# A change to a kernel

A Trainium2 kernel in raw Bass. Each change is traced through the code before it is run; then its result is given, and at the end why.

## The inputs

From the reference program:

~~~python
D_MODEL = 1024
BATCH = 1
SEQ = 512
DEPTH = 1
MEM_LEN = 256
A_HEADS = 4
A_QK_DIM = 64
A_V_DIM = 2 * A_QK_DIM
B_HEADS = 4
B_HEAD_DIM = 64
DILATED_PATTERNS = ((128, 1), (512, 4), (2048, 16))
DILATED_BLK = 128
C_HEADS = 4
C_HEAD_DIM = 64
IDX_HEADS = 8
IDX_DIM = 64
TOPK_MAX = 256
IN_SPLITS = (
    A_HEADS * 2 * A_QK_DIM,
    A_HEADS * 2 * A_QK_DIM,
    A_HEADS * A_V_DIM,
    B_HEADS * B_HEAD_DIM,
    B_HEADS * B_HEAD_DIM,
    B_HEADS * B_HEAD_DIM,
    C_HEADS * C_HEAD_DIM,
    C_HEADS * C_HEAD_DIM,
    C_HEADS * C_HEAD_DIM,
    IDX_HEADS * IDX_DIM,
    IDX_DIM,
    IDX_HEADS,
)
N_IN = 3656
MIX_WIDTH = A_HEADS * A_V_DIM + B_HEADS * B_HEAD_DIM + C_HEADS * C_HEAD_DIM
REL_BUCKETS = 32
REL_MAX_DIST = 2048
N_BIAS_HEADS = A_HEADS + B_HEADS + C_HEADS
MEM_HEADS = 4
MEM_HEAD_DIM = D_MODEL // MEM_HEADS
D_FF = 2816
CONV_WIDTH = 3
Q_BLK = 128
EPS = 1e-6
NEG = -1e30
DEPTH_2 = 2
RMS_EPS = 1e-6
MACARON_WEIGHT = 0.5
N_ODD = DEPTH_2 // 2
def setup_inputs(seed=0):
    out = dict(first_inputs(seed))
    for name, value in second_inputs(seed + 1).items():
        if name != "x":
            out[name + "_2"] = value
    return out
def setup_inputs(seed=0):
    import zlib
    import numpy as np
    out = dict(_drawn_inputs(seed))
    spreads = {}
    factors = {'lam_q1': 8.0,
     'norm_mem': 3.576,
     'pool_scale_2': 3.64,
     'mla_q_norm_g_2': 8.0,
     'mla_kv_norm_g_2': 8.0}
    for name, (base, spread) in spreads.items():
        noise = np.random.default_rng([zlib.crc32(name.encode()), seed]).standard_normal(out[name].shape)
        drawn = base * np.exp(spread * noise) if base else spread * noise
        out[name] = __import__('jax').numpy.asarray(drawn.astype(out[name].dtype))
    for name, factor in factors.items():
        out[name] = (out[name] * factor).astype(out[name].dtype)
    return out
~~~

## The kernel

This version passes the check below. Parts that the changes do not touch are left out, as marked.

~~~python
import math
from contextlib import ExitStack
import numpy as np
import concourse.bass as bass
from concourse import mybir
F32 = mybir.dt.float32
F32R = mybir.dt.float32r
ALU = mybir.AluOpType
ACT = mybir.ActivationFunctionType
AX_X = mybir.AxisListType.X
P = 128
D = 1024
DC = D // P
T = 512
QT = T // P
M = 256
# ... lines 17 to 29 left out
STREAM = [
    ("mixer", 32), ("mixer_out", 8), ("memory_kv", 16), ("memory_q", 8), ("memory_out", 8),
    ("conv_up", 2 * FC), ("conv_down", 3 * DC),
    ("ffn0_up", 2 * FC), ("ffn0_down", 3 * DC), ("pool_hyena", 16), ("pool_hyena_out", 8),
    ("ffn1_up", 2 * FC), ("ffn1_down", 3 * DC), ("ffn2_up", 2 * FC), ("ffn2_down", 3 * DC),
    ("mla_down", 4), ("mla_heads", 8), ("mla_out", 8), ("ffn3_up", 2 * FC), ("ffn3_down", 3 * DC),
]
PACKS, PACK_BASE = 0, {}
for _name, _n in STREAM:
    PACK_BASE[_name] = PACKS
    PACKS += _n
AHEAD = 3
OUTPUTS = [
    ("mixer", 32), ("mixer_out", 8), ("memory_kv", 16), ("memory_q", 8), ("memory_out", 8),
    ("conv_up", 2 * FC), ("conv_down", 8), ("ffn0_up", 2 * FC), ("ffn0_down", 8), ("pool_hyena", 16),
    ("pool_hyena_out", 8), ("ffn1_up", 2 * FC), ("ffn1_down", 8), ("ffn2_up", 2 * FC),
    ("ffn2_down", 8), ("mla_down", 4), ("mla_out", 8), ("ffn3_up", 2 * FC), ("ffn3_down", 8),
]
OUT_BASE, _o = {}, 0
for _name, _n in OUTPUTS:
    OUT_BASE[_name] = _o
    _o += _n
COLS = {}
_c = 0
for _name, _n in [
    ("norm_mix", 8), ("norm_mem", 8), ("norm_memkv", 8), ("norm_ffn", 8), ("norm_final", 8),
    ("norm_g", 48), ("final_norm_g", 8), ("subln", 1), ("q_norm", 2), ("kv_norm", 1), ("pool_scale", 4),
    ("conv_w", 3 * 2 * FC), ("conv_b", 2 * FC), ("hyena_w", 36), ("hyena_b", 12),
    ("filter_b", 3), ("filter_freq", 3), ("neg_time", 4), ("dft_weight", 1), ("nyquist", 4),
]:
    COLS[_name] = _c
    _c += _n
N_COLS = _c
COLS_OF_SET = [COLS["norm_mix"], COLS["norm_mem"], COLS["norm_ffn"], N_COLS] + \
    [COLS["norm_g"] + 8 * _n for _n in range(1, 6)] + [COLS["final_norm_g"]]
AQ, AK, BQ, BK, CQ, CK, IQ, IK, IW, AV, BV, CV = 0, 4, 8, 10, 12, 14, 16, 20, 21, 22, 26, 28
N_MIXER = 30
MIX_ORDER = [IQ, IQ + 1, IQ + 2, IQ + 3, IK, IW] + list(range(AV, N_MIXER)) + list(range(AQ, IQ)) + [30, 31]
MIX_VALUES = 6
IDX_FROM = 7
BIAS_FROM = 3
TURN_FROM = 19
TOP_FROM = 12
def top_rounds(n):
    return range(8 * (n - TOP_FROM) // 3, 8 * (n + 1 - TOP_FROM) // 3) if n >= TOP_FROM else range(0)
def value(i, step, const):
    return const if i is None else i * step + const
def every_other(t):
    at = 2 * P * (t % 2) + t // 2
    return slice(at, at + 2 * P - 1, 2)
MLA_ORDER = (2, 0, 1, 3)
# ... lines 81 to 86 stand in the diff
class Order:
    def __init__(self, engine, sem):
        self.engine, self.sem, self.n, self.i, self.per = engine, sem, 0, None, 0
    def __call__(self, ins):
        ins.then_inc(self.sem, 1)
        self.n += 1
        self.engine.wait_ge(self.sem, value(self.i, self.per, self.n))
    def loop(self, i, per):
        self.i, self.per, self.begin = i, per, self.n
    def end(self, times):
        assert self.n - self.begin == self.per, (self.n - self.begin, self.per)
        self.n, self.i = self.begin + times * self.per, None
def build_program(nc, A, out):
    ctx = ExitStack()
    def sem(name):
        return ctx.enter_context(nc.semaphore(name))
    def region(start):
        place = {"at": start}
        def put(name, shape, dt=F32):
            n = 4
            for s in shape[1:]:
                n *= s
            n = (n + 31) // 32 * 32
            t = nc.alloc_sbuf_tensor_at(name, shape, dt, offset=place["at"])
            place["at"] += n
            return t
        return put, place
    start = (nc.sbuf_base + 63) // 64 * 64
# ... lines 115 to 121 left out
    rstd = put("rstd", [P, T])
# ... lines 123 to 173 left out
    mem = put("mem", [P, DC, M])
    mem_hi = put("mem_hi", [P, DC, M], F32R)
    mem_lo = put("mem_lo", [P, DC, M], F32R)
    mem_sq = nc.alloc_sbuf_tensor_at("mem_sq", [P, DC, M], F32, offset=m2["at"])
    memv_f = put("memv_f", [P, DC, M])
    mem_k = put("mem_k", [P, DC, M])
    mem_v = put("mem_v", [P, 2, D])
    mem_q = put("mem_q", [P, DC, T])
    rstd_mem = put("rstd_mem", [P, M])
# ... lines 183 to 186 left out
    mprobs = put("mprobs", [P, 4, M])
# ... lines 188 to 291 left out
    ps = ctx.enter_context(nc.psum_tensor("ps", [P, 8, T], F32))
# ... lines 293 to 297 left out
    packs_used = sem("packs_used")
    outs_done = sem("outs_done")
# ... lines 300 to 303 left out
    chunk_ready = sem("chunk_ready")
# ... lines 305 to 345 left out
    mem_rooted = sem("mem_rooted")
# ... lines 347 to 350 left out
    memv_stored = sem("memv_stored")
# ... lines 352 to 436 left out
        def before(self, u):
            return max([0] + [v + 1 for v in range(u) if set(self.slots(v)) & set(self.slots(u))])
        def turned_at(self, s):
            return [u for u in range(self.units) if u + self.lag(u) == s]
        def heads_at(self, s, later):
            return [u // 4 for u in self.turned_at(s - later) if u % 4 == 3]
        def steps(self, later):
            return range(self.units + self.lag(self.units - 1) + later)
        def exps_before(self, u):
            return sum(self.maps(v) for v in range(u))
    att1 = Attend("mixer", 48, 1, lambda u: 2 if u < 16 else 1,
                  lambda u: [2 * (u % 2), 2 * (u % 2) + 1] if u < 16 else [u % 4],
                  lambda u: [2 * (u % 3), 2 * (u % 3) + 1] if u < 16 else [(u + 4) % 6], lambda u: 3)
    att2 = Attend("memory", 16, 2, lambda u: 1, lambda u: [(0, 1, STAT)[u % 3]], lambda u: [u % 4], lambda u: 3)
    def query_parts(n):
        source = raw[:, n % 2, :]
        slot = n % 4
        plain = source.rearrange("p (qh c x) -> p c qh x", c=2, x=P)[:, :, :, 0:64]
        parts = [(lambda w: w[:, slot, 0:4 * P].rearrange("p (c qh x) -> p c qh x", c=2, x=64), plain)]
        for side in range(2):
            for c in range(2):
                at = 4 * P + 2 * P * side + P * c
                turned = source.rearrange("p (q h c x) -> p c h q x", q=2, c=2, x=P)[:, c, :, :, 64 + 32 * side:96 + 32 * side]
                parts.append((lambda w, at=at: w[:, slot, at:at + P].rearrange("p (h q x) -> p h q x", h=2, q=2), turned))
        return parts
    block = ctx.enter_context(nc.Block())
    LIN = (lin_hi, lin_lo)
    @block.sync
# ... lines 465 to 474 stand in the diff
        def load(n, i):
            m = value(i, 4, n)
            if i is not None or n >= 2:
                sp.wait_ge(low_split, value(i, 4, n - 1))
            sp.dma_start(raw[:, n % 2, :], A["packs"][bass.ds(m, 1), :, :].rearrange("a p f -> p (a f)")
                         if i is not None else A["packs"][pack_at(n)]).then_inc(raw_arrived[n % 2], 16)
        load_x(0)
# ... lines 482 to 490 stand in the diff
            load(n, None)
        with sp.Fori(hyena // 4 - 4, mla // 4 - 8) as i:
            for n in range(32, 36):
                load(n, i)
        for n in range(mla, mla + 4):
            load(n, None)
        def load_heads(n, packs, columns):
            sp.wait_ge(low_split, n - 1)
            sp.dma_start(raw[:, n % 2, :].rearrange("p (s c) -> p s c", s=len(packs)),
                         A["packs"][heads + packs[0]:heads + packs[-1] + 1, :, columns].rearrange("s p c -> p s c")
                         ).then_inc(raw_arrived[n % 2], 16)
        heads = PACK_BASE["mla_heads"]
        load_heads(heads, range(8), slice(4 * P, 5 * P))
        load_heads(heads + 1, range(8), slice(5 * P, 6 * P))
        for g in range(4):
            load_heads(heads + 2 + g, range(2 * g, 2 * g + 2), slice(0, 4 * P))
        for n in (heads + 6, heads + 7):
            load(n, None)
        with sp.Fori(heads // 4 - 6, PACKS // 4 - 8) as i:
            for n in range(32, 36):
                load(n, i)
        for n in range(PACKS, PACKS + AHEAD):
            load(n, None)
        sp.wait_ge(stored, 16 * DC)
    @block.gpsimd
    def _(pool):
        def split_low(n, i):
            pool.wait_ge(high_split, value(i, 4, n + 1))
            pool.tensor_tensor(wlo[:, n % 4, :], raw[:, n % 2, :], whi[:, n % 4, :].bitcast(F32),
                               ALU.subtract).then_inc(low_split, 1)
        mixer_packs = PACK_BASE["mixer_out"]
        with pool.Fori(0, mixer_packs // 4) as i:
            for n in range(4):
                split_low(n, i)
        for n in range(mixer_packs, mixer_packs + AHEAD):
# ... lines 526 to 531 left out
        queries = PACK_BASE["mla_heads"] + 2
        times, rest = divmod(queries - mixer_packs - AHEAD, 4)
        with pool.Fori(0, times) as i:
            for n in range(4):
                split_low(mixer_packs + AHEAD + n, i)
# ... lines 537 to 544 left out
        times, rest = divmod(PACKS + AHEAD - queries - 4, 4)
        with pool.Fori(0, times) as i:
            for n in range(4):
                split_low(queries + 4 + n, i)
        for n in range(PACKS + AHEAD - rest, PACKS + AHEAD):
            split_low(n, None)
    @block.tensor
    def _(pe):
        def wait_bank(phase, i, step, j):
            n = OUT_BASE[phase] + j - 3
            if i is not None or n > 0:
                pe.wait_ge(outs_done, value(i, step, n))
        def pack(phase, i, per_body, j, target, rhs, chunk0=0, chunks=8, total=8, ready=None):
            hi, lo = rhs
            m = PACK_BASE[phase] + j
            pe.wait_ge(low_split, value(i, per_body, m + 1))
            for b in range(chunks):
                k = chunk0 + b
                if ready is not None:
                    pe.wait_ge(ready[0], ready[1] + k + 1)
                wh = whi[:, j % 4, b * P:(b + 1) * P]
                wl = wlo[:, j % 4, b * P:(b + 1) * P]
                pe.matmul(target, wh, hi[:, k, :], start=(k == 0), stop=False)
                pe.matmul(target, wh, lo[:, k, :], start=False, stop=False)
                mm = pe.matmul(target, wl, hi[:, k, :], start=False, stop=(k == total - 1))
            mm.then_inc(packs_used, 1)
        def stats(s):
            pe.wait_ge(squares_summed, 8 * (s + 1))
            if s:
                pe.wait_ge(root_ready, s)
            if s == 3:
                pe.wait_ge(both_sums, 1)
                pe.matmul(ps[:, 6, :], ones[:, :], sumsq[:, :], start=True, stop=True).then_inc(final_sums, 1)
            source = gained_sq if s == 3 else sumsq
            pe.matmul(ps[:, STAT, :], ones[:, :], source[:, :], start=True, stop=True).then_inc(stats_ready, 1)
        def project(phase, outputs, rhs, ready, s=None, n=T):
            for j in range(4):
                wait_bank(phase, None, 4, j)
                pack(phase, None, 4, j, ps[:, j, 0:n], rhs, ready=ready if j == 0 else None)
                if j == 0 and s is not None:
                    stats(s)
            if outputs > 4:
                with pe.Fori(1, outputs // 4) as i:
                    for j in range(4):
                        wait_bank(phase, i, 4, j)
                        pack(phase, i, 4, j, ps[:, j, 0:n], rhs)
        def project_out(phase, rhs, ready, packs_each=1, total=8):
            with pe.Fori(0, 2) as i:
                for j in range(4):
                    wait_bank(phase, i, 4, j)
                    for c in range(packs_each):
                        pack(phase, i, 4 * packs_each, packs_each * j + c, ps[:, j, :], rhs, chunk0=8 * c,
                             chunks=min(8, total - 8 * c), total=total, ready=ready if j == 0 else None)
# ... lines 598 to 618 left out
        def mixer_between(n):
            if n == IDX_FROM - 1:
                pe.wait_ge(outs_done, 6)
# ... lines 622 to 636 left out
            if 0 <= v < 8:
                pe.wait_ge(outs_done, MIX_VALUES + v + 1)
# ... lines 639 to 647 left out
        for n in range(N_MIXER):
            wait_bank("mixer", None, 4, n)
            pack("mixer", None, 4, n, ps[:, n % 4, :], LIN, ready=(chunk_ready, 0) if n == 0 else None)
            if n == 0:
                stats(0)
            mixer_between(n)
        for n in range(N_MIXER, 32):
            pe.wait_ge(low_split, n + 1)
            pe.wait_ge(packs_used, n)
            pe.sem_inc(packs_used, 1)
        pe.wait_ge(outs_done, 32)
# ... lines 659 to 676 left out
        def mixer_product(hd):
            pe.wait_ge(att1.turned_stored, 4 * (hd + 1))
            if hd:
                pe.wait_ge(att1.head_stored, hd)
            for j in range(QT):
                if hd < 4:
                    v, target = proj[:, AV + hd, j * P:(j + 1) * P], ps[:, 6, j * P:T]
                else:
                    h = hd % 4
                    tile = (BV if hd < 8 else CV) + h // 2
                    r = 64 * (h % 2)
                    v, target = proj[:, tile, j * P + r:j * P + r + 64], ps[r:r + 64, 6, j * P:T]
                mm = pe.matmul(target, v, probs_t[:, hd % 2, j, j * P:T], start=(j == 0), stop=(j == QT - 1))
            mm.then_inc(att1.head_done, 1)
        def mixer_extra(s):
            h = s - DIFF_SUMS
            if 0 <= h < HEADS:
                pe.wait_ge(diff_squares, h + 1)
                if h:
                    pe.wait_ge(diff_sums_read, h)
                pe.matmul(ps[:, STAT, :], ones[:, :], diff_sq[:, h, :], start=True, stop=True).then_inc(diff_sums, 1)
        attend(att1, mixer_scores, lambda u: (probs[att1.slots(u)[0]], u % 4 + 1), mixer_product, extra=mixer_extra)
        pe.wait_ge(att1.head_stored, 12)
        pe.wait_ge(diff_done, HEADS)
        project_out("mixer_out", (o_hi, o_lo), None)
        pe.wait_ge(mem_squares, 1)
        pe.wait_ge(root_ready, 1)
        for k in range(DC):
# ... lines 705 to 713 stand in the diff
            for c in range(2):
                for t in range(2):
                    mm = pe.transpose(ps[:, 4 + g % 2, t * M + c * P:t * M + (c + 1) * P],
                                      memv_f[:, 2 * g + c, t * P:(t + 1) * P], ident[:, :])
            mm.then_inc(memv_turned, 1)
        pe.wait_ge(outs_done, OUT_BASE["memory_out"])
        pe.wait_ge(memv_stored, 4)
        def memory_scores(u):
            h, qt = u // 4, u % 4
            if att2.bank_before(u):
                pe.wait_ge(att2.exp_ready, att2.bank_before(u))
            for c in range(2):
                mm = pe.matmul(ps[:, att2.banks(u)[0], 0:M], mem_q[:, 2 * h + c, qt * P:(qt + 1) * P], mem_k[:, 2 * h + c, :],
                               start=(c == 0), stop=(c == 1))
            mm.then_inc(att2.scores_ready, 1)
        def memory_product(h):
            pe.wait_ge(att2.turned_stored, 4 * (h + 1))
            for c in range(2):
                if h:
                    pe.wait_ge(out_ready, 2 * h - 1 + c)
                for j in range(2):
                    mm = pe.matmul(ps[:, 2 + c, :], mem_v[:, j, (2 * h + c) * P:(2 * h + c + 1) * P],
                                   mprobs_t[:, h % 2, j, :], start=(j == 0), stop=(j == 1))
                mm.then_inc(att2.head_done, 1)
        attend(att2, memory_scores, lambda u: (mprobs[:, u % 4, :], 2), memory_product)
        project_out("memory_out", (o2_hi, o2_lo), (out_ready, 0))
        def filter_layer(l):
            if l == 0:
# ... lines 742 to 747 left out
        def feed_forward(name, s, hidden_base, layer=None):
            project(name + "_up", 2 * FC, LIN, (chunk_ready, 8 * s), s=s)
# ... lines 750 to 757 left out
        pe.wait_ge(outs_done, OUT_BASE["pool_hyena"])
# ... lines 759 to 803 left out
        for j in range(4):
            wait_bank("pool_hyena", None, 4, j)
            pack("pool_hyena", None, 4, j, ps[:, j, :], LIN, ready=(chunk_ready, 32) if j == 0 else None)
            if j == 0:
                pe.wait_ge(spec_taken, 8)
                stats(4)
        with pe.Fori(1, 4) as i:
            for j in range(4):
                wait_bank("pool_hyena", i, 4, j)
                pack("pool_hyena", i, 4, j, ps[:, j, :], LIN)
# ... lines 814 to 828 left out
        def inverse(o, h):
            bank = 6 - 4 * h
            for ft in range(2):
                pe.wait_ge(y_ready, 4 * o + 2 * h + ft + 1)
                for part, wave in enumerate((cos_i, sin_i)):
                    first, last = ft == 0 and part == 0, ft == 1 and part == 1
                    for i in range(4):
                        target = ps[:, bank + i // 2, 256 * (i % 2):256 * (i % 2) + 256]
                        if o == 0:
                            odd, at = i // 2, 256 * (i % 2) + i // 2
                            mm = pe.matmul(target, wave[:, ft, at:at + 2 * P - 1:2], y_all[:, h, ft, part, odd, :],
                                           start=(first and i % 2 == 0), stop=(last and i % 2 == 1), skip_group_check=True)
                        else:
                            tile, odd = i // 2, i % 2
                            mm = pe.matmul(target, y_all[:, h, ft, part, odd, tile * P:(tile + 1) * P], wave[:, ft, odd:T:2],
                                           start=(first and i % 2 == 0), stop=(last and i % 2 == 1), skip_group_check=True)
# ... lines 845 to 854 left out
        pe.wait_ge(outs_done, OUT_BASE["pool_hyena_out"])
# ... lines 856 to 877 left out
        for j in range(4):
            wait_bank("mla_down", None, 4, j)
            pack("mla_down", None, 4, j, ps[:, j, :], LIN, ready=(chunk_ready, 56) if j == 0 else None)
            if j == 0:
                stats(7)
# ... lines 883 to 889 left out
        pe.wait_ge(outs_done, OUT_BASE["mla_out"])
        def three(target, weights, act, first=True, last=True, used=False):
            (wh, wl), (hi, lo) = weights, act
            mm = pe.matmul(target, wh, hi, start=first, stop=False)
            if used:
                mm.then_inc(packs_used, 1)
            pe.matmul(target, wh, lo, start=False, stop=False)
            return pe.matmul(target, wl, hi, start=False, stop=last)
# ... lines 898 to 903 left out
        heads = PACK_BASE["mla_heads"]
# ... lines 905 to 910 left out
        for n in range(8, 16):
            t, half = n % 8 // 2, n % 2
            target = up_bank(n)
            hi, lo = latent(2, slice(t * P, (t + 1) * P))
            wh, wl = [w[:, 1, half * T:(half + 1) * T] for w in (whi, wlo)]
            mm = pe.matmul(target, hi, wh, start=True, stop=False)
            if n == 8:
                mm.then_inc(packs_used, 1)
            pe.matmul(target, lo, wh, start=False, stop=False)
            pe.matmul(target, hi, wl, start=False, stop=True).then_inc(up_ready, 1)
        def up_block(m, target, blocks, used=False):
            for c in range(2):
                weights = [w[:, m % 4, blocks[c] * P:(blocks[c] + 1) * P] for w in (whi, wlo)]
                mm = three(target, weights, latent(c), c == 0, c == 1, used and c == 0)
# ... lines 925 to 936 left out
        def latent_scores(s):
# ... lines 938 to 941 left out
            for p in range(2):
# ... lines 943 to 948 left out
                if s == 0 and p == 0:
                    mm.then_inc(packs_used, 1)
# ... lines 951 to 975 left out
        for s in range(LAT_STEPS + 5):
            if s < LAT_STEPS:
                latent_scores(s)
            if s in (1, 2):
                pe.wait_ge(low_split, heads + 6 + s)
                pe.sem_inc(packs_used, 1)
# ... lines 982 to 991 left out
        stats(9)
    @block.scalar
    def _(act):
        order = Order(act, act_order)
        def split_high(n, i=None, per=4):
            act.wait_ge(raw_arrived[n % 2], value(i, 8 * per, 16 * (n // 2 + 1)))
            if i is not None or n >= 4:
                act.wait_ge(packs_used, value(i, per, n - 3))
            act.activation(whi[:, n % 4, :], raw[:, n % 2, :], ACT.Copy).then_inc(high_split, 1)
        def split_only(phase, packs):
            base = PACK_BASE[phase] + AHEAD
            with act.Fori(0, packs // 4) as i:
                for j in range(4):
                    split_high(base + j, i)
        def chunk(s, d, i, ready):
            c = 8 * s + d
            row = bass.ds(value(i, 4, d), 1)
            act.wait_ge(ready[0], value(i, 4, ready[1] + d + 1))
# ... lines 1010 to 1012 left out
            if s == 3:
                act.activation(gained_squares[:, d % 2, :], x[:, row, :].rearrange("p a t -> p (a t)"), ACT.Square,
                               scale=cols[:, bass.ds(value(i, 4, COLS["norm_final"] + d), 1)]).then_inc(gained_squared, 1)
            act.wait_ge(gain_applied, value(i, 4, c + 1))
            act.activation(lin_hi[:, row, :].rearrange("p a t -> p (a t)"), gained[:, d % 2, :], ACT.Copy).then_inc(chunk_high, 1)
        def root(s):
            act.wait_ge(stats_ready, s + 1)
            act.activation(rstd[:, :], ps[:, STAT, :], ACT.Sqrt, scale=1.0 / D,
                           bias=eps2_c if s == 3 else eps_c).then_inc(root_ready, 1)
            if s == 3:
                act.wait_ge(final_sums, 1)
                act.activation(scratch[:, 0, :], ps[:, 6, :], ACT.Sqrt, scale=1.0 / D, bias=eps_c).then_inc(final_rooted, 1)
        def project(phase, packs, s):
            base = PACK_BASE[phase] + AHEAD
            split_high(base)
            root(s)
            for j in range(1, 4):
                split_high(base + j)
            if packs > 4:
                with act.Fori(1, packs // 4) as i:
                    for j in range(4):
                        split_high(base + j, i)
        def residual(phase, s, packs_each=1):
            base = PACK_BASE[phase] + AHEAD
            with act.Fori(0, 2) as i:
                for j in range(4):
                    for c in range(packs_each):
                        split_high(base + packs_each * j + c, i, 4 * packs_each)
                    chunk(s, j, i, (outs_done, OUT_BASE[phase]))
# ... lines 1042 to 1052 left out
        def feed_forward(n, name, s, conv=False, layer=None):
            base, outs = PACK_BASE[name + "_up"] + AHEAD, OUT_BASE[name + "_up"]
            def up_step(i, g, first=False):
                split_high(base + 2 * g, i)
                if first:
                    root(s)
                split_high(base + 2 * g + 1, i)
                f = value(i, 2, g)
                if conv:
                    for side in range(2):
                        act.wait_ge(outs_done, value(i, 4, outs + 2 * g + 1 + side))
# ... lines 1064 to 1066 left out
                        act.activation(conved[:, 2 * g + side, :], padded[:, side, 2:2 + T], ACT.Identity,
                                       scale=cols[:, bass.ds(tile + (COLS["conv_w"] + 2 * 2 * FC), 1)],
                                       bias=cols[:, bass.ds(tile + COLS["conv_b"], 1)]).then_inc(conv_begun, 1)
                    act.wait_ge(conv_gate, value(i, 2, g + 1))
                    g_buf, h_buf = conved[:, 2 * g, :], conved[:, 2 * g + 1, :]
                else:
                    act.wait_ge(outs_done, value(i, 4, outs + 2 * g + 1))
# ... lines 1074 to 1076 left out
                act.activation(act_hi[:, bass.ds(f, 1), :].rearrange("p a t -> p (a t)"), h_buf, ACT.Copy).then_inc(hidden_high, 1)
            up_step(None, 0, first=True)
            up_step(None, 1)
            with act.Fori(1, FC // 2) as i:
# ... lines 1081 to 1094 left out
        for d in range(DC):
            chunk(0, d, None, (x_arrived[d // 2], 15 - d))
            if d in (1, 5, 7):
                split_high((d - 1) // 2 - d // 5)
        def load_table(hd):
            src = bass.AP(bias_scratch.tensor, hd * P * WIDTH + P - 1, [[WIDTH - 1, P], [1, T]])
            act.dma_start(table[:, hd % 2, :], src).then_inc(table_arrived[hd % 2], 16)
        for n in range(32):
            split_high(AHEAD + n)
            if n == 0:
                root(0)
# ... lines 1106 to 1129 left out
        def attend(A_, exps, store_to, outs, extra=None):
            for s in A_.steps(4):
                for u in A_.turned_at(s):
# ... lines 1133 to 1135 left out
                    target, blocks = store_to(u)
                    act.activation(target, ps[:, 4 + u % 2, 0:blocks * P].rearrange("p (b q) -> p b q", q=P),
# ... lines 1138 to 1155 left out
            if hd < 4:
                act.activation(diff_out[:, hd, :], ps[:, 6, :], ACT.Copy).then_inc(att1.head_stored, 1)
            else:
                r, chunk_ = 64 * (hd % 2), 4 + (hd - 4) // 2
                act.activation(o_hi[r:r + 64, chunk_, :], ps[r:r + 64, 6, :], ACT.Copy).then_inc(out_high, 1)
        def mixer_extra(s):
            h = s - DIFF_SUMS + 2
            if 0 <= h < HEADS:
                act.wait_ge(att1.head_stored, HEADS)
                act.activation(diff_sq[:, h, :], diff_out[:, h, :], ACT.Square).then_inc(diff_squares, 1)
            if s == DIFF_SCALED - 2:
                act.wait_ge(diff_sums_read, HEADS)
                order(act.activation(diff_root[:, :, :], diff_root[:, :, :], ACT.Ln))
            h = s - DIFF_SCALED + 1
            if 0 <= h < HEADS:
                act.activation(diff_root[:, h, :], diff_root[:, h, :], ACT.Exp, scale=-0.5).then_inc(diff_rooted, 1)
            h = s - DIFF_SCALED - 1
            if 0 <= h < HEADS:
                act.wait_ge(diff_scaled, h + 1)
                act.activation(o_hi[:, h, :], diff_out[:, h, :], ACT.Copy).then_inc(diff_high, 1)
        act.wait_ge(idx_added, 24)
        attend(att1, mixer_exps, lambda u: (probs_t[:, (u // 4) % 2, 0:u % 4 + 1, (u % 4) * P:(u % 4 + 1) * P], u % 4 + 1),
               mixer_outs, extra=mixer_extra)
        act.dma_start(mem[:, :, :], A["mem_t"]).then_inc(mem_arrived, 16)
        act.wait_ge(mem_arrived, 16)
        act.activation(mem_sq[:, :, :], mem[:, :, :], ACT.Square).then_inc(mem_squares, 1)
        act.wait_ge(mem_gained, DC)
        act.activation(mem_hi[:, :, :], mem[:, :, :], ACT.Copy).then_inc(mem_high, 1)
# ... lines 1184 to 1191 stand in the diff
                           ACT.Copy).then_inc(memv_stored, 1)
        def plain_exps(A_, buf, n):
            def exps(u):
                bank, b = A_.banks(u)[0], u % 4
                act.wait_ge(A_.max_ready, u + 1)
                if A_.before(u):
                    act.wait_ge(A_.turned, A_.before(u))
                act.activation(buf[:, b, :], ps[:, bank, 0:n], ACT.Exp, bias=negmax[:, b:b + 1],
                               accum_out=expsum[:, b:b + 1]).then_inc(A_.exp_ready, 1)
            return exps
        def memory_outs(h):
            for c in range(2):
                act.wait_ge(att2.head_done, 2 * h + c + 1)
                act.activation(o2_hi[:, 2 * h + c, :], ps[:, 2 + c, :], ACT.Copy).then_inc(out_high, 1)
        attend(att2, plain_exps(att2, mprobs, M),
               lambda u: (mprobs_t[:, (u // 4) % 2, :, (u % 4) * P:(u % 4 + 1) * P], 2), memory_outs)
        residual("memory_out", 2)
        for buf, name in [(zpos[:, :], "zpos"), (fw[0:33, 0, :], "fw1"), (fw[:, 1, :], "fw2"), (fw[:, 2, :], "fw3")]:
            act.dma_start(buf, A[name]).then_inc(mlp_arrived, 16)
        for half in range(2):
            for odd in range(2):
                act.dma_start(time_rows[64 * half:64 * (half + 1), 4 * odd:4 * odd + 4],
                              A["cols"][odd::2, COLS["neg_time"]:COLS["neg_time"] + 4]).then_inc(times_arrived, 16)
        feed_forward(0, "conv", 2, conv=True, layer=0)
        filter_layer(1)
        feed_forward(1, "ffn0", 3, layer=2)
        for wave, name in ((cos_f, "dcos"), (sin_f, "dsin")):
            for half in range(2):
# ... lines 1220 to 1259 left out
        base, outs = PACK_BASE["pool_hyena"] + AHEAD, OUT_BASE["pool_hyena"]
        n = 0
        for j in range(16):
            split_high(base + j)
            if j == 0:
                root(4)
# ... lines 1266 to 1270 left out
            if part != 2:
                at = HY_ORDER[j] - 4
                act.wait_ge(outs_done, outs + j + 1)
# ... lines 1274 to 1276 left out
        def turned_store(target, n0, bank):
            for c in range(4):
                act.wait_ge(hy_turned, n0 + c + 1)
                act.activation(target[:, :, c * P:(c + 1) * P], ps[:, bank + c, :].rearrange("p (t c) -> p t c", c=P),
# ... lines 1281 to 1313 left out
        base, outs, heads = PACK_BASE["mla_down"] + AHEAD, OUT_BASE["mla_down"], PACK_BASE["mla_heads"]
        def latent_square(j):
            k = MLA_ORDER[j]
            act.wait_ge(outs_done, outs + j + 1)
# ... lines 1318 to 1325 left out
        def split_queries(n):
            act.wait_ge(raw_arrived[n % 2], 16 * (n // 2 + 1))
            act.wait_ge(packs_used, n - 3)
# ... lines 1329 to 1332 left out
        split_high(base)
        root(7)
        split_high(heads)
        latent_square(0)
        split_high(heads + 1)
# ... lines 1338 to 1345 left out
        def up_store(n, target):
            act.wait_ge(up_ready, n + 1)
            act.activation(target, ps[:, n % 4, :], ACT.Copy).then_inc(up_stored, 1)
        for n in range(24):
# ... lines 1350 to 1357 left out
            elif n in (18, 20):
                split_high(heads + 6 + (n - 18) // 2)
# ... lines 1360 to 1377 left out
        for s in range(LAT_STEPS + 5):
# ... lines 1379 to 1392 left out
            if s in (1, 2, 3):
                split_high(PACK_BASE["mla_out"] + s - 1)
        residual("mla_out", 8)
        feed_forward(4, "ffn3", 8)
        root(9)
# ... lines 1398 to 1401 left out
    def _(dve):
        order = Order(dve, dve_order)
        def chunk(s, d, i, ready):
            c = 8 * s + d
            row = bass.ds(value(i, 4, d), 1)
            dve.wait_ge(ready[0], value(i, 4, ready[1] + d + 1))
            dve.tensor_scalar(gained[:, d % 2, :], x[:, row, :].rearrange("p a t -> p (a t)"),
                              cols[:, bass.ds(value(i, 4, COLS_OF_SET[s] + d), 1)], None, ALU.mult).then_inc(gain_applied, 1)
            dve.wait_ge(chunk_high, value(i, 4, c + 1))
            dve.tensor_tensor(lin_lo[:, row, :].rearrange("p a t -> p (a t)"), gained[:, d % 2, :],
                              lin_hi[:, row, :].rearrange("p a t -> p (a t)").bitcast(F32), ALU.subtract).then_inc(chunk_ready, 1)
# ... lines 1413 to 1419 left out
        def norm(s):
            dve.wait_ge(root_ready, s + 1)
            order(dve.reciprocal(rstd[:, :], rstd[:, :]))
            if s == 3:
                dve.wait_ge(final_sums, 1)
            order(dve.memset(sumsq[:, :], 0.0))
        def residual(phase, s, packs_each=1, factor=1.0):
            base, outs = PACK_BASE[phase], OUT_BASE[phase]
            with dve.Fori(0, 2) as i:
                order.loop(i, 4 if s == 3 else 0)
                for j in range(4):
                    row = bass.ds(value(i, 4, j), 1)
                    dve.wait_ge(packs_used, value(i, 4 * packs_each, base + packs_each * (j + 1)))
                    xc = x[:, row, :].rearrange("p a t -> p (a t)")
                    dve.scalar_tensor_tensor(out=xc, in0=ps[:, j, :], scalar=factor, in1=xc, op0=ALU.mult,
                                             op1=ALU.add).then_inc(outs_done, 1)
                    chunk(s, j, i, (outs_done, outs))
# ... lines 1437 to 1446 left out
        def feed_forward(n, name, s, conv=False, factor=0.5, layer=None):
            base, outs = PACK_BASE[name + "_up"], OUT_BASE[name + "_up"]
            norm(s)
# ... lines 1450 to 1456 left out
            def up_step(i, g):
                f = value(i, 2, g)
                for side in range(2):
                    dve.wait_ge(packs_used, value(i, 4, base + 2 * g + side + 1))
                    target = padded[:, side, 2:2 + T] if conv else (gate, up)[side][:, g, :]
                    dve.tensor_tensor(target, ps[:, 2 * g + side, :], rstd[:, :], ALU.mult).then_inc(outs_done, 1)
                done = value(i, 4, outs + 2 * g + 2)
                if conv:
                    dve.wait_ge(outs_done, done)
                    for side in range(2):
# ... lines 1467 to 1469 left out
                        order(dve.scalar_tensor_tensor(
                            out=acc, in0=padded[:, side, 1:1 + T], scalar=cols[:, bass.ds(tile + (COLS["conv_w"] + 2 * FC), 1)],
                            in1=acc, op0=ALU.mult, op1=ALU.add))
                        ins = dve.scalar_tensor_tensor(
                            out=acc, in0=padded[:, side, 0:T], scalar=cols[:, bass.ds(tile + COLS["conv_w"], 1)],
# ... lines 1475 to 1480 left out
                else:
                    dve.wait_ge(outs_done, done)
# ... lines 1483 to 1486 left out
                low = act_lo[:, bass.ds(f, 1), :].rearrange("p a t -> p (a t)")
                high = act_hi[:, bass.ds(f, 1), :].rearrange("p a t -> p (a t)").bitcast(F32)
# ... lines 1489 to 1491 left out
            with dve.Fori(0, FC // 2) as i:
# ... lines 1493 to 1519 left out
        norm(0)
# ... lines 1521 to 1549 left out
        for n in range(N_MIXER):
            dve.wait_ge(packs_used, n + 1)
            dve.tensor_tensor(proj[:, MIX_ORDER[n], :], ps[:, n % 4, :], rstd[:, :],
                              ALU.mult).then_inc(outs_done, 1 if n < N_MIXER - 1 else 3)
# ... lines 1554 to 1606 left out
            if hd < 4:
                return
            r, chunk_ = 64 * (hd % 2), 4 + (hd - 4) // 2
            dve.wait_ge(out_high, hd - 3)
            dve.tensor_tensor(o_lo[r:r + 64, chunk_, :], ps[r:r + 64, 6, :], o_hi[r:r + 64, chunk_, :].bitcast(F32),
                              ALU.subtract).then_inc(att1.head_stored, 1)
        def mixer_extra(s):
            h = s - DIFF_SUMS - 1
            if 0 <= h < HEADS:
                dve.wait_ge(diff_sums, h + 1)
                dve.tensor_scalar(diff_root[:, h, :], ps[:, STAT, :], 1.0 / P, EPS, ALU.mult, ALU.add).then_inc(diff_sums_read, 1)
            h = s - DIFF_SCALED
            if 0 <= h < HEADS:
                dve.wait_ge(diff_rooted, h + 1)
                dve.scalar_tensor_tensor(out=diff_out[:, h, :], in0=diff_out[:, h, :], scalar=small[:, 3:4],
                                         in1=diff_root[:, h, :], op0=ALU.mult, op1=ALU.mult).then_inc(diff_scaled, 1)
            h = s - DIFF_SCALED - 5
            if 0 <= h < HEADS:
                dve.wait_ge(diff_scaled, HEADS)
                dve.wait_ge(diff_high, h + 1)
                dve.tensor_tensor(o_lo[:, h, :], diff_out[:, h, :], o_hi[:, h, :].bitcast(F32), ALU.subtract).then_inc(diff_done, 1)
        attend(att1, mixer_scoring, mixer_norming, mixer_lows, extra=mixer_extra)
        dve.wait_ge(mem_squares, 1)
        for k in range(DC):
            dve.tensor_scalar(mem[:, k, :], mem[:, k, :], col("norm_memkv", k), None, ALU.mult).then_inc(mem_gained, 1)
        dve.wait_ge(mem_high, 1)
        dve.tensor_tensor(mem_lo[:, :, :], mem[:, :, :], mem_hi[:, :, :].bitcast(F32), ALU.subtract).then_inc(mem_ready, 1)
        residual("mixer_out", 1)
# ... lines 1635 to 1654 stand in the diff
                dve.wait_ge(A_.scores_ready, u + 1)
                dve.tensor_reduce(negmax[:, b:b + 1], ps[:, bank, 0:n], AX_X, ALU.max,
                                  negate=True).then_inc(A_.max_ready, 1)
            return scoring
        def plain_norming(A_, buf):
            def norming(u):
                b = u % 4
                dve.wait_ge(A_.exp_ready, u + 1)
                order(dve.reciprocal(invsum[:, b:b + 1], expsum[:, b:b + 1]))
                p = buf[:, b, :]
                dve.tensor_scalar(p, p, invsum[:, b:b + 1], None, ALU.mult).then_inc(A_.probs_ready, 1)
            return norming
        def memory_lows(h):
            for c in range(2):
                k = 2 * h + c
                dve.wait_ge(out_high, 8 + k + 1)
                dve.tensor_tensor(o2_lo[:, k, :], ps[:, 2 + c, :], o2_hi[:, k, :].bitcast(F32), ALU.subtract).then_inc(out_ready, 1)
        attend(att2, plain_scoring(att2, M), plain_norming(att2, mprobs), memory_lows)
        residual("memory_out", 2)
        feed_forward(0, "conv", 2, conv=True, factor=1.0, layer=0)
        dve.scalar_tensor_tensor(out=gained_sq[:, :], in0=sumsq[:, :], scalar=EPS, in1=gained_sq[:, :], op0=ALU.mult,
                                 op1=ALU.add).then_inc(both_sums, 1)
        filter_layer(1)
        feed_forward(1, "ffn0", 3, layer=2)
        for t in range(QT):
            for k, c in enumerate(FILT_ORDER):
                cut = slice(c * T, (c + 1) * T)
                target = filt[:, t % 2, cut]
# ... lines 1683 to 1688 left out
                ins = dve.tensor_tensor(target, ps[:, c, :], decayed[:, cut], ALU.mult)
# ... lines 1690 to 1733 left out
        norm(4)
# ... lines 1735 to 1739 left out
        base, outs = PACK_BASE["pool_hyena"], OUT_BASE["pool_hyena"]
        n = 0
        for j in range(16):
            part, c = j // 4, j % 4
            dve.wait_ge(packs_used, base + j + 1)
            if part == 2:
                if c == 0:
                    dve.wait_ge(pool_count_arrived, 16)
                dve.tensor_tensor(pool_in[:, 16:16 + T], ps[:, j % 4, :], rstd[:, :], ALU.mult).then_inc(outs_done, 1)
                dve.wait_ge(outs_done, outs + j + 1)
# ... lines 1750 to 1761 left out
            dve.tensor_tensor(window[:, n % 2, 1:1 + T], ps[:, j % 4, :], rstd[:, :], ALU.mult).then_inc(outs_done, 1)
            dve.wait_ge(outs_done, outs + j + 1)
# ... lines 1764 to 1840 left out
        norm(7)
        base = PACK_BASE["mla_down"]
        def latent_take(j):
            dve.wait_ge(packs_used, base + j + 1)
            dve.tensor_tensor(cq[:, MLA_ORDER[j], :], ps[:, j, :], rstd[:, :], ALU.mult).then_inc(outs_done, 1)
        def latent_norm(k, root, gain):
            dve.wait_ge(lat_rooted, 2 - root)
            dve.scalar_tensor_tensor(out=cq[:, k, :], in0=cq[:, k, :], scalar=gain, in1=cq_root[:, root, :], op0=ALU.mult,
# ... lines 1849 to 1858 left out
        dve.wait_ge(packs_used, base + 4)
        dve.tensor_tensor(roped[64:P, :], ps[64:P, 3, :], rstd[64:P, :], ALU.mult).then_inc(outs_done, 1)
# ... lines 1861 to 1864 left out
        dve.wait_ge(outs_done, OUT_BASE["mla_down"] + 4)
# ... lines 1866 to 1903 left out
        norm(9)
        for d in range(DC):
            dve.scalar_tensor_tensor(out=x[:, d, :], in0=x[:, d, :], scalar=col("final_norm_g", d), in1=rstd[:, :],
# ... lines 1907 to 1953 left out
def kernel(**inputs):
# ... lines 1955 to 1983 left out
    packs += [pairs, tiles(w["mla_w_o_2"][0])] + ffn(1, 1) + [np.zeros((AHEAD, P, D), f4)]
    packs = np.ascontiguousarray(np.concatenate(packs))
    assert packs.shape[0] == PACKS + AHEAD, packs.shape
# ... lines 1987 to 1995 left out
    arrays = {
# ... lines 1997 to 1999 left out
        "mem_t": np.ascontiguousarray(w["mem"][0].T.reshape(DC, P, M).transpose(1, 0, 2)),
# ... lines 2001 to 2019 left out
~~~

## The check

Each version is built for the chip and then run in the instruction-level simulator with its race detector on. The run must end, and the outputs must be finite and agree with the reference within bounds. A version can fail by a data race, a semaphore race, a deadlock, NaN or inf, wrong values, a read of memory that it has not written, or a refusal by the build. The simulator fills memory that was never written with NaN and refuses most reads of bytes that still belong to an earlier tile.

## Change 1, to the kernel above

~~~diff
--- before.py
+++ after.py
@@ -81,6 +81,8 @@
 HY_ORDER = list(range(12, 16)) + list(range(4, 8)) + list(range(4)) + list(range(8, 12))
 FILT_ORDER = (0, 2, 1, 3)
 LAT_STEPS = 16
+MEM_ORDER = [n for g in range(8) for n in (2 * g, 2 * g + 1, 16 + g)]
+FIRST_QUERY = 2
 DIFF_SUMS = 32
 DIFF_SCALED = DIFF_SUMS + 7
 TOP_AT = (0, 0, 2 * P, 5 * P)
@@ -465,10 +467,12 @@
     def _(sp):
         def load_x(q):
             sp.dma_start(x[:, 2 * q:2 * q + 2, :], A["x_t"][:, 2 * q:2 * q + 2, :]).then_inc(x_arrived[q], 16)
-        mla, hyena = PACK_BASE["mla_down"], PACK_BASE["pool_hyena"]
+        kv, mla, hyena = PACK_BASE["memory_kv"], PACK_BASE["mla_down"], PACK_BASE["pool_hyena"]
         def pack_at(n):
             if n < 32:
                 return MIX_ORDER[n]
+            if kv <= n < kv + 24:
+                return kv + MEM_ORDER[n - kv]
             if hyena <= n < hyena + 16:
                 return hyena + HY_ORDER[n - hyena]
             return mla + MLA_ORDER[n - mla] if mla <= n < mla + 4 else n
@@ -482,9 +486,9 @@
         load(0, None)
         for q in range(1, 4):
             load_x(q)
-        for n in range(1, 32):
+        for n in range(1, kv + 24):
             load(n, None)
-        with sp.Fori(0, hyena // 4 - 8) as i:
+        with sp.Fori(kv // 4 - 2, hyena // 4 - 8) as i:
             for n in range(32, 36):
                 load(n, i)
         for n in range(hyena, hyena + 16):
@@ -705,9 +709,17 @@
             mm = pe.matmul(ps[:, STAT, 0:M], ones[:, :], mem_sq[:, k, :], start=(k == 0), stop=(k == DC - 1))
         mm.then_inc(mem_sums, 1)
         pe.wait_ge(mem_ready, 1)
-        project("memory_kv", 16, (mem_hi, mem_lo), None, n=M)
-        pe.wait_ge(mem_rooted, 1)
-        project("memory_q", 8, LIN, (chunk_ready, 8), s=1)
+        for p in range(24):
+            wait_bank("memory_kv", None, 4, p)
+            if p == 1:
+                pe.wait_ge(mem_rooted, 1)
+            if MEM_ORDER[p] < 16:
+                pack("memory_kv", None, 4, p, ps[:, p % 4, 0:M], (mem_hi, mem_lo))
+            else:
+                pack("memory_kv", None, 4, p, ps[:, p % 4, :], LIN, ready=(chunk_ready, 8) if p == FIRST_QUERY else None)
+            if p == FIRST_QUERY:
+                stats(1)
+        pe.wait_ge(outs_done, OUT_BASE["memory_kv"] + 23)
         for g in range(4):
             if g >= 2:
                 pe.wait_ge(memv_stored, g - 1)
@@ -1184,8 +1196,10 @@
         residual("mixer_out", 1)
         act.wait_ge(mem_sums, 1)
         act.activation(rstd_mem[:, :], ps[:, STAT, 0:M], ACT.Sqrt, scale=1.0 / D, bias=eps_c).then_inc(mem_rooted, 1)
-        split_only("memory_kv", 16)
-        project("memory_q", 8, 1)
+        for p in range(24):
+            split_high(PACK_BASE["memory_kv"] + AHEAD + p)
+            if p == FIRST_QUERY:
+                root(1)
         for g in range(4):
             act.wait_ge(memv_turned, g + 1)
             act.activation(mem_v[:, :, 2 * g * P:2 * (g + 1) * P], ps[:, 4 + g % 2, :].rearrange("p (t c) -> p t c", t=2),
@@ -1635,20 +1649,17 @@
         dve.wait_ge(mem_rooted, 1)
         order(dve.reciprocal(rstd_mem[:, :], rstd_mem[:, :]))
         base = PACK_BASE["memory_kv"]
-        for target, first in ((mem_k, 0), (memv_f, 8)):
-            with dve.Fori(0, 2) as i:
-                for j in range(4):
-                    dve.wait_ge(packs_used, value(i, 4, base + first + j + 1))
-                    dve.tensor_tensor(target[:, bass.ds(value(i, 4, j), 1), :].rearrange("p a t -> p (a t)"), ps[:, j, 0:M],
-                                      rstd_mem[:, :], ALU.mult).then_inc(outs_done, 1)
-        norm(1)
-        base = PACK_BASE["memory_q"]
-        with dve.Fori(0, 2) as i:
-            for j in range(4):
-                dve.wait_ge(packs_used, value(i, 4, base + j + 1))
-                dve.scalar_tensor_tensor(out=mem_q[:, bass.ds(value(i, 4, j), 1), :].rearrange("p a t -> p (a t)"),
-                                         in0=ps[:, j, :], scalar=1.0 / 16, in1=rstd[:, :], op0=ALU.mult,
-                                         op1=ALU.mult).then_inc(outs_done, 1)
+        for p in range(24):
+            n = MEM_ORDER[p]
+            dve.wait_ge(packs_used, base + p + 1)
+            if n < 16:
+                target = (mem_k, memv_f)[n // 8][:, n % 8, :]
+                dve.tensor_tensor(target, ps[:, p % 4, 0:M], rstd_mem[:, :], ALU.mult).then_inc(outs_done, 1)
+            else:
+                if p == FIRST_QUERY:
+                    norm(1)
+                dve.scalar_tensor_tensor(out=mem_q[:, n - 16, :], in0=ps[:, p % 4, :], scalar=1.0 / 16, in1=rstd[:, :],
+                                         op0=ALU.mult, op1=ALU.mult).then_inc(outs_done, 1)
         def plain_scoring(A_, n):
             def scoring(u):
                 bank, b = A_.banks(u)[0], u % 4
~~~

### Trace

1. The hunks in the diff's order.
 - Module: adds `MEM_ORDER` (24 entries) and `FIRST_QUERY = 2`.
 - Sync: adds `kv` and a branch in `pack_at`; the unrolled loads now run 1..kv+23, and the following Fori starts at `kv // 4 - 2`. These touch `raw`, `raw_arrived` and `low_split`.
 - Tensor: two `project` calls become one 24-step loop over banks 0 to 3 with `stats(1)` inside on `STAT`; `mem_rooted` is waited at p=1, and a wait on `outs_done` follows the loop.
 - Scalar: 24 `split_high` calls with `root(1)` after p=2.
 - Vector: one 24-step loop writing `mem_k`, `memv_f` and `mem_q`, with `norm(1)` at p=2.

2. Constants. FC = 2816/128 = 22. Pack bases: mixer 0, mixer_out 32, memory_kv 40, memory_q 56, memory_out 64, conv_up 72, conv_down 116, ffn0_up 140, ffn0_down 184, pool_hyena 208. Output bases: mixer_out 32, memory_kv 40, memory_q 56, memory_out 64. `MEM_ORDER` is 0,1,16, 2,3,17, ..., 14,15,23. Index 2 holds 16, so `FIRST_QUERY` names the first query. Every value 0..23 appears once.

3. Do the loads cover each pack once? Unrolled n runs to 63. For 32..39 `pack_at` falls through to `n`; for 40..63 it gives 40+MEM_ORDER, so n=42 loads pack 56 (query tile 0) and n=63 loads pack 63. The Fori runs i=8..43: its first value is 8·4+32 = 64, its last 43·4+35 = 207. Hyena starts at 208, so there is neither a gap nor a repeat. Each load still waits `low_split >= n-1`, meaning pack n-2 has left its `raw` slot.

4. Do the splits line up? Scalar previously split 43..58 and then 59..66. Now `PACK_BASE["memory_kv"] + AHEAD + p` gives 43..66, the same 24. Each waits `packs_used >= n-3`; for n=43 that is 40, so pack 39, which last used weight slot 3, is done. The low splitter counts packs in stream order and is unaffected by which tile a slot carries. In `pack`, `j % 4` equals m % 4 because 40 is a multiple of 4.

5. PSUM banks 0 to 3. `wait_bank("memory_kv", None, 4, p)` waits `outs_done >= 37+p`. At p=0 that is 37: mixer_out's fifth output (index 36, bank 0) has been taken. At p=4 it is 41: output 40 (bank 0) has been taken. At p=23 it is 60: output 59 (p=19, bank 3) has been taken. Vector increments `outs_done` once per p in both branches, 24 in total, bringing it to 64. A key tile writes 256 columns and a query tile 512 in the same bank. `start=(k == 0)` opens each group, and a first matmul clears bits over the whole bank as the Trainium skill's PSUM page states, so widths do not interfere when the previous group has been drained.

6. Does `stats(1)` overwrite the memory sums in `STAT`? The old wait on `mem_rooted` came between the projections. The new one is at p=1, before `stats(1)` at p=2. Scalar increments `mem_rooted` with the Sqrt that reads `ps[:, STAT, 0:M]`, so that read has completed. `stats(1)` also waits `squares_summed` 16 and `root_ready` 1, as before.

7. Can the engines lock up around p=1 and p=2?
 - Tensor at p=1 waits `mem_rooted`. Scalar reaches that after `residual("mixer_out", 1)` and `mem_sums`, which Tensor issued before its p=0; of Tensor's packs the residual needs only mixer_out's, beside Vector. It closes.
 - Tensor at p=2 needs `low_split` 43: pack 42 was split during the mixer_out residual (35..42). It needs `chunk_ready` 16, from Vector's residual, which precedes Vector's memory code.
 - Scalar's p=0,1,2 splits (43, 44, 45) need `packs_used` 40, 41, 42. The last is pack 41, i.e. Tensor's p=1. Load 45 needs `low_split` 44, i.e. pack 43, which Scalar splits at p=0. Then `root(1)` waits `stats_ready` 2, which Tensor issues directly after pack 42.
 - Vector takes p=0 and p=1, waits `packs_used` 43, and enters `norm(1)`, waiting `root_ready` 2.
 - Tensor at p=6 needs `outs_done` 43, Vector's p=2 output. By then `root(1)` is reachable, since Scalar needed nothing past pack 42's stats. Tensor at p=5 needs pack 45's low split, already issued ahead of the root.
 No cycle appears.

8. Middle and last trips. p=12 is tile 8, the first `memv_f` write: low split 53, `outs_done` 49. p=22 is tile 15; p=23 is query 7, waiting low split 64. Scalar's p=23 splits 66, needing `packs_used` 63, which pack 62 gives; its load comes from Fori trip i=8.

9. `rstd`, `sumsq` and ordering on Vector. `norm(1)` orders the reciprocal through `order`, so the in-place result is complete before the p=2 read; this matters because the Vector page says the drain is no fence for a same-engine read. Vector waits `root_ready` before `memset(sumsq)`; root follows `stats_ready`, so Tensor has read `sumsq`. Key/value tiles use `rstd_mem`, whose reciprocal is also ordered. Number of `order` calls is unchanged, so later wait values hold.

10. Does writing `mem_q` early hit live bytes? `mem_q` is its own `put`, following `mem_v`, so by these lines it does not overlap `mem_hi` or `mem_lo`, which are still being read until p=22. `mem_sq` is placed at `m2["at"]`; if `memv_f` comes from that region it shares those 8192 bytes. The reads of `mem_sq` ended before `mem_sums`, and Vector waits `mem_rooted` first. Region names are among the left-out lines; aliasing with earlier mixer buffers cannot be read, though the first `mem_q` write follows `packs_used` 43, after all mixer_out matmuls.

11. The transposes read all of `memv_f`. The last value tile is p=22, output index 62, so `outs_done >= 40+23 = 63` covers it exactly. `outs_done` 64 then precedes the scores, covering `mem_q`. `chunk` does not rewrite LIN until `residual("memory_out", 2)`, whose packs come after.

12. Values and legality: `mem_k[:, n % 8]` takes tiles 0..7, `memv_f` tiles 8..15, `mem_q[:, n-16]` queries 0..7, with the same operations, scale 1/16 and shapes. Each Vector instruction reads one PSUM tensor. The left-over name `base` is reassigned before the printed later uses.

13. Nothing found fails. The riskiest access is `stats(1)` into `STAT` in the middle of the key/value projection; `if p == 1: pe.wait_ge(mem_rooted, 1)` closes it, and the `+ 23` wait is tight yet sufficient. The version is expected to pass.

Verdict before the run: it passes the check (chance of passing: 90 in 100).

### Result

The version passed the check. It also gave the right result on a Trainium2 chip.

## Why change 1 passed

A near version failed with a data race:

~~~text
RaceCondition: Single-core race (core 0)
READ(memv_f_85) without proper synchronization with prior op WRITE(memv_f_85) which is DVE instruction #519, but this READ is only synchronized with DVE instructions through #517.
Prior Instruction I-12158 : DVE TensorTensor wait:S[packs_used]>=62 out=[dt.float32@memv_f_85_set+1536:[[2048, 128], [1, 256]]] in=[dt.float32@ps_set+512:[[4096, 128], [1, 256]], dt.float32@rstd_mem_89_set:[[256, 128], [1, 256]]] op=AluOpType.mult  update:S[outs_done]++1
[cut]
~~~

From that version to this one:

~~~diff
--- before.py
+++ after.py
@@ -720,4 +720,5 @@
             if p == FIRST_QUERY:
                 stats(1)
+        pe.wait_ge(outs_done, OUT_BASE["memory_kv"] + 23)
         for g in range(4):
             if g >= 2:
~~~

The place most easily broken was the step from the merged loop to the transposes that read `memv_f`. The loop's last wait on `outs_done` is at p=23, for 40+23-3 = 60, which covers Vector's takes only through p=19. The value tiles 14 and 15 are taken at p=21 and p=22, so their writes lie beyond it. `pe.wait_ge(outs_done, OUT_BASE["memory_kv"] + 23)` asks for 63, the count after p=22, so every `memv_f` write has finished.

The near version lacks only that line. Its message names DVE #519, waiting `packs_used` 62: p=21, value tile 14, offset 1536 = slot 6, bank 1. The read was ordered only through #517, which is p=19, just as the wait for 60 gives. The part of the message shown does not print the reader; it is likely the g=3 transpose, which reads slots 6 and 7.

Before the change, `project("memory_q", 8, ...)` stood between: its last bank wait, 56+7-3 = 60, covered all sixteen key and value outputs, 40 to 55. Interleaving the queries removed that cover. The rule, from code and message together: where Tensor's reads are ordered by a wait on Vector's count, that wait must reach the last write of those bytes.

The trace in hindsight. Step 11 decided it: index 62 is the last value tile, and "covers it exactly" holds, since 40+23 = 63. Step 5's wait of 60 at p=23 is the number that shows why the added line is needed. Step 10 rested on left-out lines for where `memv_f` and its neighbours lie and left earlier aliasing open; the pass settles that the checker found no conflict there on its run. Step 7's finding of no deadlock is borne out too: the run ended, on the simulator and the chip.

To carry over. When projections sharing a ring of banks are interleaved, compare the last bank wait's count with the index of the last write that the following reads need; a phase that used to stand between may have been supplying that order.
